# A change to a kernel

A Trainium2 kernel in Tile. Each change is traced through the code before it is run; then its result is given, and at the end why.

## The inputs

From the reference program:

~~~python
D_MODEL = 1024
BATCH = 1
SEQ = 1024
DEPTH = 1
CHUNK = 64
EPS = 1e-6
GLA_HEADS = 4
GLA_DK = 128
GLA_DV = 128
GLA_LOWRANK = 16
GLA_TAU = 16.0
GLA_QK = GLA_HEADS * GLA_DK
GLA_V = GLA_HEADS * GLA_DV
SGU_GROUPS = 4
SGU_GROUP_DIM = 128
SGU_BLOCK = 128
SGU_W = SGU_GROUPS * SGU_GROUP_DIM
PEER_HEADS = 8
PEER_DKEY = 256
PEER_NKEYS = 128
PEER_TOPK = 16
PEER_EXPERTS = PEER_NKEYS * PEER_NKEYS
PEER_TOKEN_BLOCK = 128
IN_COLS = (GLA_QK, GLA_QK, GLA_V, GLA_V, GLA_LOWRANK, SGU_W, SGU_W, D_MODEL, D_MODEL)
IN_WIDTH = sum(IN_COLS)
kernel_name = "hybrid_gla_sgu_peer_block"
_drawn_inputs = setup_inputs
def setup_inputs(seed: int = 0) -> dict:
    key = jax.random.key(seed)
    ks = jax.random.split(key, 24)
    f32 = jnp.float32
    L, D = DEPTH, D_MODEL
    nrm = lambda k, shape, scale: jax.random.normal(k, shape, f32) * scale
    return {
        "x": jax.random.normal(ks[0], (BATCH, SEQ, D), f32),
        "norm1_g": 1.0 + nrm(ks[1], (L, D), 0.02),
        "w_in": nrm(ks[2], (L, D, IN_WIDTH), D ** -0.5),
        "w_gate_up": nrm(ks[3], (L, GLA_LOWRANK, GLA_QK), GLA_LOWRANK ** -0.5),
        "b_gate": 1.0 + nrm(ks[4], (L, GLA_QK), 0.1),
        "gla_norm_g": 1.0 + nrm(ks[5], (L, GLA_V), 0.02),
        "sgu_ln_g": 1.0 + nrm(ks[6], (L, SGU_W), 0.02),
        "sgu_ln_b": nrm(ks[7], (L, SGU_W), 0.02),
        "sgu_w": nrm(ks[8], (L, SGU_GROUPS, SGU_BLOCK, SGU_BLOCK), 0.5 * SGU_BLOCK ** -0.5),
        "sgu_b": 1.0 + nrm(ks[9], (L, SGU_GROUPS, SGU_BLOCK), 0.02),
        "w_branch_a": nrm(ks[10], (L, GLA_V, D), GLA_V ** -0.5),
        "w_branch_b": nrm(ks[11], (L, SGU_W, D), SGU_W ** -0.5),
        "w_out": nrm(ks[12], (L, D, D), D ** -0.5),
        "norm2_g": 1.0 + nrm(ks[13], (L, D), 0.02),
        "peer_wq": nrm(ks[14], (L, D, PEER_HEADS * PEER_DKEY), D ** -0.5),
        "peer_k1": nrm(ks[15], (L, PEER_NKEYS, PEER_DKEY // 2), (PEER_DKEY // 2) ** -0.5),
        "peer_k2": nrm(ks[16], (L, PEER_NKEYS, PEER_DKEY // 2), (PEER_DKEY // 2) ** -0.5),
        "peer_u": nrm(ks[17], (L, PEER_EXPERTS, D), D ** -0.5),
        "peer_v": nrm(ks[18], (L, PEER_EXPERTS, D), PEER_HEADS ** -0.5),
        "final_g": 1.0 + nrm(ks[19], (D,), 0.02),
    }
def setup_inputs(seed=0):
    import zlib
    import numpy as np
    out = dict(_drawn_inputs(seed))
    spreads = {}
    factors = {'gla_norm_g': 64.664,
     'sgu_ln_g': 140.776,
     'sgu_ln_b': 138.804,
     'sgu_b': 65.345,
     'final_g': 22.737,
     'norm2_g': 20.09}
    for name, (base, spread) in spreads.items():
        noise = np.random.default_rng([zlib.crc32(name.encode()), seed]).standard_normal(out[name].shape)
        drawn = base * np.exp(spread * noise) if base else spread * noise
        out[name] = __import__('jax').numpy.asarray(drawn.astype(out[name].dtype))
    for name, factor in factors.items():
        out[name] = (out[name] * factor).astype(out[name].dtype)
    return out
~~~

## The kernel

This version passes the check below. Parts that the changes do not touch are left out, as marked.

~~~python
from contextlib import ExitStack
import concourse.bass as bass
import concourse.tile as tile
from concourse.ap import dram_disjoint_views
from concourse import mybir
from concourse.masks import make_identity
from concourse._compat import with_exitstack
F32 = mybir.dt.float32
F32R = mybir.dt.float32r
BF16 = mybir.dt.bfloat16
I32 = mybir.dt.int32
U32 = mybir.dt.uint32
AF = mybir.ActivationFunctionType
ALU = mybir.AluOpType
AX = mybir.AxisListType
SYNC = mybir.DependencyInfo(mybir.DependencyClass.Sync, mybir.DependencyReason.DATA)
NOSYNC = mybir.DependencyInfo(mybir.DependencyClass.NoSync, mybir.DependencyReason.DATA)
PSUM = bass.MemoryType.PSUM
DRAM = bass.MemoryType.DRAM
P = 128
T = 1024
D = 1024
DC = D // P
NBLK = T // P
EPS = 1e-6
HEADS = 8
TOPK = 16
HK = HEADS * TOPK
NEG = -3.0e38
GROUPS = ("ddd", "dd", "ggg")
HEAD = 38
GSTART = 12
RATE_U0 = .7
SPREAD = 2
GI = 3
GVB = 6
GUB = 3
WZB = 2
ARB = 2
GB_ = 3
RAWB = 3
UAHEAD = 2
VAHEAD = 3
ROWV = 1
RATE_TOPK = 0.9
WRB = 3
RATE_SCAT = 2.5
RATE_ZERO = 0.4
RATE_GATHER = 0.75
RECTS = ((0, 1, 16), (1, 3, 8), (4, 4, 4), (8, 8, 1))
NCAND = sum(na * nb for _, na, nb in RECTS)
CH_SV, CH_K, CH_V, CH_R, CH_SU, CH_Q, CH_GA, CH_GB = 0, 4, 8, 12, 16, 20, 24, 32
@with_exitstack
def block_kernel(ctx: ExitStack, tc: tile.TileContext, a, out):
    nc = tc.nc
    kinds = "".join(GROUPS)
    DB = [b for b in range(NBLK) if kinds[b] == "d"]
    GB = [b for b in range(NBLK) if kinds[b] == "g"]
    NB = len(DB)
    TB = NB * P
    const = ctx.enter_context(tc.tile_pool(name="const", bufs=1))
    keep = ctx.enter_context(tc.tile_pool(name="keep", bufs=1))
    dram = ctx.enter_context(tc.tile_pool(name="dram", bufs=1, space=DRAM))
    pmm = ctx.enter_context(tc.tile_pool(name="pmm", bufs=4, space=PSUM))
    fx0 = ctx.enter_context(ExitStack())
    pools = {"sm": fx0.enter_context(tc.tile_pool(name="psm", bufs=4, space=PSUM))}
    fr = fx0.enter_context(tc.tile_pool(name="fr", bufs=1))
    tkx = ctx.enter_context(ExitStack())
    kd = tkx.enter_context(tc.tile_pool(name="kd", bufs=1, side="right"))
    tk = tkx.enter_context(tc.tile_pool(name="tk", bufs=1, side="right"))
    ident = const.tile([P, P], F32, name="ident")
    make_identity(nc, ident)
    iota_f = const.tile([P, TOPK], F32, name="iota_f")
    nc.gpsimd.iota(iota_f, pattern=[[1, TOPK]], base=0, channel_multiplier=0,
                   allow_small_or_imprecise_dtypes=True)
    h_d = [dram.tile([P, D], F32, name=f"h_d{b}") for b in range(NBLK)]
    n2_d = [dram.tile([P, D], F32, name=f"n2_d{b}") for b in range(NBLK)]
    s_d = [dram.tile([P, 2 * HEADS, P], F32, name=f"s_d{b}") for b in range(NBLK)]
    idx_f, gate = {}, {}
    for b in range(NBLK):
        idx_f[b] = (fr if b in DB else keep).tile([P, HK], F32, name=f"idx_f{b}")
        gate[b] = (kd if b in DB else keep).tile([P, HK], F32, name=f"gate{b}")
    g_d = {b: dram.tile([P * P, P], F32, name=f"g_d{b}") for b in DB}
    g_v = {b: dram_disjoint_views(g_d[b], TOPK) for b in DB}
    col = const.tile([P, 1], F32, name="col")
    nc.gpsimd.iota(col, pattern=[[0, 1]], base=0, channel_multiplier=1, allow_small_or_imprecise_dtypes=True)
    ZW = 256
    zero = fr.tile([P, ZW], F32, name="zero")
    nc.vector.memset(zero, 0.0)
    state0 = fr.tile([P, 4, P], F32, name="state", tag="state", bufs=2)
    nc.vector.memset(state0, 0.0)
    S = {"state": state0}
    last = {}
    def paced(ins):
        if "pe" in last:
            tc.add_manual_dep(ins.ins, last["pe"].name, SYNC, reason="pace")
        return ins.ins
    def queued(ins, engine):
        if engine in last:
            tc.add_manual_dep(ins.ins, last[engine].name, NOSYNC, reason="pace")
    def mm_ps(name):
        t = pmm.tile([P, 512], F32, name=name, tag="mm")
        return t
    def sm_ps(name):
        t = pools["sm"].tile([P, 512], F32, name=name, tag="sm")
        return t
    def rstd_of(pool, ss, scale, n, name):
        v = pool.tile([P, n], F32, name=name + "v", tag=name + "v", bufs=2)
        nc.vector.tensor_scalar(v, ss, scale, EPS, op0=ALU.mult, op1=ALU.add)
        i = pool.tile([P, n], I32, name=name + "i", tag=name + "i", bufs=2)
        nc.vector.tensor_scalar(i, v.bitcast(I32), 1, None, op0=ALU.arith_shift_right)
        r = pool.tile([P, n], F32, name=name + "r", tag=name + "r", bufs=2)
        nc.vector.tensor_scalar(r.bitcast(I32), i, -1.0, float(0x5f3759df), op0=ALU.mult, op1=ALU.add)
        q = pool.tile([P, n], F32, name=name + "q", tag=name + "q", bufs=2)
        for _ in range(3):
            nc.vector.tensor_tensor(q, r, r, op=ALU.mult)
            nc.vector.scalar_tensor_tensor(q, q, -0.5, v, op0=ALU.mult, op1=ALU.mult)
            nc.vector.scalar_tensor_tensor(r, q, 1.5, r, op0=ALU.add, op1=ALU.mult)
        return r
    def square_half(pool, ss, x, half, junk):
        nc.scalar.activation(junk, x[:, half * 512:(half + 1) * 512], AF.Square, accum_out=ss[:, half:half + 1])
    def ss_tile(pool, name):
        return pool.tile([P, 2], F32, name=name + "ss", tag=name + "ss", bufs=3)
    def rstd_rows(pool, ss, name):
        s1 = pool.tile([P, 1], F32, name=name + "s1", tag=name + "s1", bufs=2)
        nc.vector.tensor_tensor(s1, ss[:, 0:1], ss[:, 1:2], op=ALU.add)
        return rstd_of(pool, s1, 1.0 / D, 1, name)
    def scale_rows(o, x, r, g):
        for half in range(2):
            hs = slice(half * 512, (half + 1) * 512)
            nc.vector.scalar_tensor_tensor(o[:, hs], x[:, hs], r, g[:, hs], op0=ALU.mult, op1=ALU.mult)
    def transpose_split(src, hi, lo, nch):
        for c0 in range(0, nch, 4):
            ps = sm_ps("tp")
            for c in range(4):
                nc.tensor.transpose(ps[:, c * P:(c + 1) * P], src[:, (c0 + c) * P:(c0 + c + 1) * P], ident)
            pv = ps.rearrange("p (c t) -> p c t", c=4)
            nc.scalar.activation(hi[:, c0:c0 + 4, :], pv, AF.Copy)
            nc.vector.tensor_tensor(lo[:, c0:c0 + 4, :], pv, hi[:, c0:c0 + 4, :].bitcast(F32), op=ALU.subtract)
    kT = const.tile([P, 2, P], F32, name="kT")
    wgb = fr.tile([17, 512], F32, name="wgb")
    wga = wgb
    mask = fr.tile([P, P], F32, name="mask")
    nc.gpsimd.iota(mask, pattern=[[-1, P]], base=0, channel_multiplier=1,
                   allow_small_or_imprecise_dtypes=True)
    nc.vector.tensor_scalar(mask, mask, 0.0, None, op0=ALU.is_gt)
    nc.vector.memset(mask[64:128, 0:64], 0.0)
    ind = fr.tile([P, 2], F32, name="ind")
    nc.vector.memset(ind, 0.0)
    nc.vector.memset(ind[0:64, 0:1], 1.0)
    nc.vector.memset(ind[64:128, 1:2], 1.0)
    def bcast_row(pool, src, n, name, tag=None, bufs=1):
        t = pool.tile([P, n], F32, name=name, tag=tag or name, bufs=bufs)
        nc.sync.dma_start(t, src.to_broadcast([P, n]))
        return t
    wal = fr.tile([P, DC, 16], F32, name="wal")
    wsp = fr.tile([P, 4, P], F32, name="wsp")
    lnT = fr.tile([P, 2, 4], F32, name="lnT")
    sgb = fr.tile([P, 512], F32, name="sgb")
    gout = fr.tile([P, 512], F32, name="gout")
    def load_constants():
# ... lines 162 to 168 left out
        ones = fr.tile([P, P], F32, name="ones")
# ... lines 170 to 178 left out
    def front_all(groups, pump, after_group):
        TGM = max(len(g) for g in groups) * P
        fx = ExitStack()
        fp = fx.enter_context(tc.tile_pool(name="fp", bufs=1))
        wp = fx.enter_context(tc.tile_pool(name="wp", bufs=2))
        wk = fx.enter_context(tc.tile_pool(name="wk", bufs=2))
        def load_w(src, c0, n):
            hi = wp.tile([P, DC, n * P], F32R, name="whi", tag="whi")
            lo = wp.tile([P, DC, n * P], F32R, name="wlo", tag="wlo")
            for j in range(n):
                raw = wp.tile([P, DC, P], F32, name="wraw", tag="wraw", bufs=WRB)
                nc.sync.dma_start(raw, src[c0 + j])
                sl = slice(j * P, (j + 1) * P)
                nc.scalar.activation(hi[:, :, sl], raw, AF.Copy)
                nc.vector.tensor_tensor(lo[:, :, sl], raw, hi[:, :, sl].bitcast(F32), op=ALU.subtract)
            return hi, lo
        def mm3(ps, lh, ll, rh, rl, n, stop=True):
            for c in range(n):
                nc.tensor.matmul(ps, lh(c), rh(c), start=c == 0, stop=False)
                nc.tensor.matmul(ps, lh(c), rl(c), start=False, stop=False)
                mm = nc.tensor.matmul(ps, ll(c), rh(c), start=False, stop=stop and c == n - 1)
            last["pe"] = mm.ins
            pump(n * 3 * ps.shape[-1] / 2400.0)
        def pair(name, tag, n, TG):
            hi = fp.tile([P, n, TGM], F32R, name=name + "h", tag=tag + "h")
            lo = fp.tile([P, n, TGM], F32R, name=name + "l", tag=tag + "l")
            return hi[:, :, :TG], lo[:, :, :TG]
        def proj_nat(G, src, c0, evac, m):
            mh, ml = m
            for half in range(2):
                hi, lo = load_w(src, c0 + 2 * half, 2)
                for b in range(G["nb"]):
                    bl = slice(b * P, (b + 1) * P)
                    ps = mm_ps("pn")
                    mm3(ps[:, :256], lambda c: mh[:, c, bl], lambda c: ml[:, c, bl],
                        lambda c: hi[:, c, :], lambda c: lo[:, c, :], DC)
                    evac(b, slice(half * 256, (half + 1) * 256), ps[:, :256])
        def proj_tr(G, src, c0, n, evac, m):
            mh, ml = m
            TG = G["TG"]
            for c2 in range(0, n, 2):
                hi, lo = load_w(src, c0 + c2, 2)
                for j in range(2):
                    sl = slice(j * P, (j + 1) * P)
                    ps = mm_ps("pt")
                    mm3(ps[:, :TG], lambda c: hi[:, c, sl], lambda c: lo[:, c, sl],
                        lambda c: mh[:, c, :], lambda c: ml[:, c, :], DC)
                    evac(c2 + j, ps[:, :TG])
        def w5(name):
            t = wk.tile([P, 512], F32, name=name, tag="w5", bufs=4)
            return t
        def per_block(G, name, tag):
            return [fp.tile([P, 512], F32, name=name, tag=f"{tag}{b}") for b in range(G["nb"])]
        def sq():
            t = wk.tile([P, 512], F32, name="sq", tag="sq", bufs=1)
            return t
        def norm1_load(G):
            G["kv"] = []
            for b in range(G["nb"]):
                x = fp.tile([P, D], F32, name="kv", tag=f"kv{b}")
                t0 = (G["g0"] + b) * P
                nc.sync.dma_start(x, a["x"][t0:t0 + P, :])
                G["kv"].append(x)
                if b == 0:
                    G["g1"] = bcast_row(fp, a["g1"], D, "g1", "grow")
        def norm1_rows(G, b):
            x = G["kv"][b]
            ss = ss_tile(wk, "r1")
            for half in range(2):
                square_half(wk, ss, x, half, sq())
            scale_rows(x, x, rstd_rows(wk, ss, "r1"), G["g1"])
        def norm1_tr(G):
            G["n1"] = pair("n1", "nA", DC, G["TG"])
            for b in range(G["nb"]):
                bl = slice(b * P, (b + 1) * P)
                transpose_split(G["kv"][b], G["n1"][0][:, :, bl], G["n1"][1][:, :, bl], DC)
        def sv_proj(G):
            G["sv"] = per_block(G, "sv", "s")
            proj_nat(G, a["wt"], CH_SV, lambda b, sl, ps: nc.scalar.activation(
                G["sv"][b][:, sl], ps, AF.Gelu_apprx_tanh), G["n1"])
        def sgu_block(G, b):
            sv, su, (ybh, ybl) = G["sv"][b], G["su"], G["yb"]
            st = wk.tile([P, 6], F32, name="st", tag="st")
            nc.vector.bn_stats(st, sv)
            mv = wk.tile([P, 2], F32, name="mv", tag="mv")
            nc.vector.bn_aggr(mv, st)
            r = rstd_of(wk, mv[:, 1:2], 1.0, 1, "rv")
            vn = w5("vn")
            nc.vector.tensor_scalar(vn, sv, mv[:, 0:1], r, op0=ALU.subtract, op1=ALU.mult)
            ps = sm_ps("mix")
            t = w5("yb")
            for g in range(4):
                gs = slice(g * P, (g + 1) * P)
                nc.tensor.matmul(ps[:, gs], vn[:, gs], wsp[:, g, :], start=True, stop=True)
                nc.vector.scalar_tensor_tensor(t[:, gs], ps[:, gs], lnT[:, 0, g:g + 1], sgb[:, gs],
                                               op0=ALU.mult, op1=ALU.add)
            bl = slice(b * P, (b + 1) * P)
            yb = t.rearrange("p (g t) -> p g t", g=4)
            nc.vector.tensor_tensor(yb, yb, su[:, :, bl], op=ALU.mult)
            nc.scalar.activation(ybh[:, :, bl], yb, AF.Copy)
            nc.vector.tensor_tensor(ybl[:, :, bl], yb, ybh[:, :, bl].bitcast(F32), op=ALU.subtract)
        def decay_block(G, b):
            bl = slice(b * P, (b + 1) * P)
            zp = sm_ps("zp")
            nc.tensor.matmul(zp, G["alr"][:, bl], wga, start=True, stop=True)
            la = w5("la")
            nc.scalar.activation(la, zp, AF.Abs)
            nc.scalar.activation(la, la, AF.Exp, scale=-1.0)
            return zp, la
        def decay_ln(zp, la):
            nc.scalar.activation(la, la, AF.Ln, bias=1.0)
            nc.vector.scalar_tensor_tensor(la, zp, 0.0, la, op0=ALU.min, op1=ALU.subtract)
        def decay_rest(G, b, la):
            sp = sm_ps("sp")
            nc.tensor.matmul(sp, mask, la, start=True, stop=True)
            nc.scalar.activation(G["kd"][b], sp, AF.Exp, scale=1.0 / 16.0)
            tp = sm_ps("tot")
            for h in range(4):
                nc.tensor.matmul(tp[:, h * 2:h * 2 + 2], la[:, h * P:(h + 1) * P], ind, start=True, stop=True)
            dec = fp.tile([P, 8], F32, name="dec", tag=f"dec{b}")
            nc.scalar.activation(dec, tp[:, 0:8], AF.Exp, scale=1.0 / 16.0)
            G["dec"].append(dec)
        def state_block(G, b):
            kd, vv, dec = G["kd"][b], G["vv"][b], G["dec"][b]
            op = sm_ps("op")
            for ch in range(2):
                c64 = slice(ch * 64, ch * 64 + 64)
                kv = sm_ps("kv")
                for h in range(4):
                    nc.tensor.matmul(kv[:, h * P:(h + 1) * P], kd[c64, h * P:(h + 1) * P],
                                     vv[c64, h * P:(h + 1) * P], start=True, stop=True)
                new = fr.tile([P, 4, P], F32, name="state", tag="state", bufs=2)
                for h in range(4):
                    nc.vector.scalar_tensor_tensor(new[:, h, :], S["state"][:, h, :],
                                                   dec[:, h * 2 + ch:h * 2 + ch + 1],
                                                   kv[:, h * P:(h + 1) * P], op0=ALU.mult, op1=ALU.add)
                S["state"] = new
                for h in range(4):
                    nc.tensor.matmul(op[c64, h * P:(h + 1) * P],
                                     G["qT"][:, h, b * P + ch * 64:b * P + ch * 64 + 64], new[:, h, :],
                                     start=True, stop=True)
            ss = wk.tile([P, 4], F32, name="oss", tag="oss")
            on = vv
            for h in range(4):
                nc.scalar.activation(on[:, h * P:(h + 1) * P], op[:, h * P:(h + 1) * P], AF.Square,
                                     accum_out=ss[:, h:h + 1])
            r = rstd_of(wk, ss, 1.0 / P, 4, "ro")
            for h in range(4):
                hs = slice(h * P, (h + 1) * P)
                nc.scalar.activation(on[:, hs], op[:, hs], AF.Copy, scale=r[:, h:h + 1])
        def branches(G):
            TG, nb, n1 = G["TG"], G["nb"], G["n1"]
            su = fp.tile([P, 4, TGM], F32, name="su", tag="q")
            G["su"] = su[:, :, :TG]
            proj_tr(G, a["wt"], CH_SU, 4, lambda c, ps: nc.scalar.activation(
                G["su"][:, c, :], ps, AF.Gelu_apprx_tanh), n1)
            alr = fp.tile([17, TGM], F32, name="alr")
            nc.vector.memset(alr, 1.0)
            wah = wp.tile([P, DC, P], F32R, name="wah", tag="whi")
            wall = wp.tile([P, DC, P], F32R, name="wall", tag="wlo")
            nc.scalar.activation(wah, n1[0][:, :, 0:P].bitcast(F32), AF.Copy, scale=0.0)
            nc.scalar.activation(wall, n1[0][:, :, 0:P].bitcast(F32), AF.Copy, scale=0.0)
            nc.scalar.activation(wah[:, :, 0:16], wal, AF.Copy)
            nc.vector.tensor_tensor(wall[:, :, 0:16], wal, wah[:, :, 0:16].bitcast(F32), op=ALU.subtract)
            ps = mm_ps("pa")
            mm3(ps[:, :TG], lambda c: wah[:, c, :], lambda c: wall[:, c, :],
                lambda c: n1[0][:, c, :], lambda c: n1[1][:, c, :], DC)
            nc.scalar.activation(alr[0:16, :TG], ps[0:16, :TG], AF.Copy)
            G["alr"], G["dec"] = alr, []
            kv = [fp.tile([P, D], F32, name="kv", tag=f"kv{b}") for b in range(nb)]
            G["kd"] = [t[:, 0:512] for t in kv]
            G["vv"] = [t[:, 512:1024] for t in kv]
            G["yb"] = pair("yb", "yb", 4, TG)
            zl = [decay_block(G, b) for b in range(nb)]
            for zp, la in zl:
                decay_ln(zp, la)
            for b in range(nb):
                decay_rest(G, b, zl[b][1])
            for b in range(nb):
                sgu_block(G, b)
            proj_nat(G, a["wt"], CH_V, lambda b, sl, ps: nc.scalar.activation(G["vv"][b][:, sl], ps, AF.Copy), n1)
            proj_nat(G, a["wt"], CH_K, lambda b, sl, ps: nc.vector.tensor_tensor(
                G["kd"][b][:, sl], G["kd"][b][:, sl], ps, op=ALU.mult), n1)
            qT = fp.tile([P, 4, TGM], F32, name="qT", tag="q")
            G["qT"] = qT
            proj_tr(G, a["wt"], CH_Q, 4, lambda c, ps: nc.scalar.activation(
                qT[:, c, :TG], ps, AF.Copy, scale=float(P) ** -0.5), n1)
            for b in range(nb):
                state_block(G, b)
            G["rs"] = per_block(G, "rs", "s")
            def r_evac(b, sl, ps):
                th = wk.tile([P, 256], F32, name="th", tag="th")
                nc.scalar.activation(th, ps, AF.Tanh, scale=0.5)
                rs = G["rs"][b][:, sl]
                nc.vector.scalar_tensor_tensor(rs, th, 1.0, ps, op0=ALU.add, op1=ALU.mult)
                nc.vector.tensor_tensor(rs, rs, gout[:, sl], op=ALU.mult)
            proj_nat(G, a["wt"], CH_R, r_evac, n1)
            G["ya"] = pair("ya", "ya", 4, TG)
            for b in range(nb):
                bl = slice(b * P, (b + 1) * P)
                nc.vector.tensor_tensor(G["vv"][b], G["vv"][b], G["rs"][b], op=ALU.mult)
                transpose_split(G["vv"][b], G["ya"][0][:, :, bl], G["ya"][1][:, :, bl], 4)
        def merge(G, nxt):
            TG, nb, n1 = G["TG"], G["nb"], G["n1"]
            (yah, yal), (ybh, ybl) = G["ya"], G["yb"]
            mh, ml = pair("m", "nB", DC, TG)
            if nxt:
                norm1_load(nxt)
            for c2 in range(0, DC, 2):
                tgs = {}
                for br, base in ((0, CH_GA), (1, CH_GB)):
                    def g_evac(j, ps):
                        tg = wk.tile([P, TGM], F32, name="tg", tag="tg", bufs=6)
                        nc.scalar.activation(tg[:, :TG], ps, AF.Tanh, scale=0.5)
                        tgs[br, j] = tg[:, :TG]
                    proj_tr(G, a["wt"], base + c2, 2, g_evac, n1)
                wh, wl = load_w(a["wab"], c2, 2)
                for j in range(2):
                    sl = slice(j * P, (j + 1) * P)
                    for br, yh, yl in ((0, yah, yal), (1, ybh, ybl)):
                        pb = mm_ps("pb")
                        mm3(pb[:, :TG], lambda c: wh[:, br * 4 + c, sl], lambda c: wl[:, br * 4 + c, sl],
                            lambda c: yh[:, c, :], lambda c: yl[:, c, :], 4)
                        tg = tgs[br, j]
                        nc.vector.scalar_tensor_tensor(tg, tg, 1.0, pb[:, :TG], op0=ALU.add, op1=ALU.mult)
                    u0, u1 = tgs[0, j], tgs[1, j]
                    nc.vector.tensor_tensor(u0, u0, u1, op=ALU.add)
                    nc.scalar.activation(mh[:, c2 + j, :], u0, AF.Copy)
                    nc.vector.tensor_tensor(ml[:, c2 + j, :], u0, mh[:, c2 + j, :].bitcast(F32),
                                            op=ALU.subtract)
                if nxt and c2 < 2 * nxt["nb"]:
                    norm1_rows(nxt, c2 // 2)
            if nxt:
                norm1_tr(nxt)
            g2 = bcast_row(fp, a["g2"], D, "g2", "grow")
            ht = [fp.tile([P, D], F32, name="ht", tag=("yah", "yal", "ybh")[b]) for b in range(nb)]
            for b in range(nb):
                t0 = (G["g0"] + b) * P
                nc.sync.dma_start(ht[b], a["x"][t0:t0 + P, :])
            ss = [ss_tile(wk, "r2") for b in range(nb)]
            for q2 in range(2):
                def o_evac(b, sl, ps):
                    hs = ht[b][:, q2 * 512 + sl.start:q2 * 512 + sl.stop]
                    nc.vector.scalar_tensor_tensor(hs, ps, 0.5, hs, op0=ALU.mult, op1=ALU.add)
                    if sl.start:
                        square_half(wk, ss[b], ht[b], q2, sq())
                proj_nat(G, a["wo"], 4 * q2, o_evac, (mh, ml))
            for b in range(nb):
                nc.sync.dma_start(h_d[G["g0"] + b], ht[b])
                scale_rows(ht[b], ht[b], rstd_rows(wk, ss[b], "r2"), g2)
                nc.sync.dma_start(n2_d[G["g0"] + b], ht[b])
            if nxt:
                sv_proj(nxt)
            G["n2"] = pair("n2", "nB", DC, TG)
            for b in range(nb):
                bl = slice(b * P, (b + 1) * P)
                transpose_split(ht[b], G["n2"][0][:, :, bl], G["n2"][1][:, :, bl], DC)
        def queries(G):
            TG, nb = G["TG"], G["nb"]
            late = []
            def scores():
                c, qp = late.pop(0)
                sps = sm_ps("sps")
                for b in range(nb):
                    nc.tensor.matmul(sps[:, b * P:(b + 1) * P], qp[:, b * P:(b + 1) * P], kT[:, c % 2, :],
                                     start=True, stop=True)
                sc = wk.tile([P, TGM], F32, name="sc", tag="tg", bufs=6)
                nc.scalar.activation(sc[:, :TG], sps[:, :TG], AF.Copy)
                for b in range(nb):
                    nc.sync.dma_start(s_d[G["g0"] + b][:, c, :], sc[:, b * P:(b + 1) * P])
            def q_evac(c, ps):
                qp = wk.tile([P, TGM], F32, name="qp", tag="tg", bufs=6)
                nc.scalar.activation(qp[:, :TG], ps, AF.Copy)
                if late:
                    scores()
                late.append((c, qp))
            proj_tr(G, a["wq"], 0, 2 * HEADS, q_evac, G["n2"])
            scores()
        Gs, g0 = [], 0
        for ks in groups:
            Gs.append({"g0": g0, "nb": len(ks), "TG": len(ks) * P})
            g0 += len(ks)
        norm1_load(Gs[0])
        for b in range(Gs[0]["nb"]):
            norm1_rows(Gs[0], b)
        norm1_tr(Gs[0])
        sv_proj(Gs[0])
        load_constants()
        for n, G in enumerate(Gs):
            branches(G)
            merge(G, Gs[n + 1] if n + 1 < len(Gs) else None)
            queries(G)
            after_group(G)
        return fx
    def top16(v, ix, s):
        n = s.shape[-1]
        nc.vector.max(v[:, 0:8], s)
        nc.vector.max_index(ix[:, 0:8], v[:, 0:8], s)
        s2 = tk.tile([P, P], F32, name="s2")
        nc.vector.match_replace(out=s2[:, :n], in_to_replace=v[:, 0:8], in_values=s, imm_value=NEG)
        nc.vector.max(v[:, 8:16], s2[:, :n])
        nc.vector.max_index(ix[:, 8:16], v[:, 8:16], s2[:, :n])
    def topk_steps(b):
        vals = tk.tile([P, HK], F32, name="vals")
        pos = tk.tile([P, HK], U32, name="pos")
        ix = tk.tile([P, 2, HK], U32, name="ix")
        for h in range(HEADS):
            hs = slice(h * TOPK, (h + 1) * TOPK)
            s = tk.tile([P, 2, P], F32, name="s")
            nc.sync.dma_start(s, s_d[b][:, 2 * h:2 * h + 2, :])
            v = tk.tile([P, 2, TOPK], F32, name="v")
            for half in range(2):
                top16(v[:, half, :], ix[:, half, hs], s[:, half, :])
            cd = tk.tile([P, NCAND], F32, name="cd")
# ... lines 493 to 503 left out
        xi = tk.tile([P, 2, HK], BF16, name="xi")
# ... lines 505 to 508 left out
        ab = tk.tile([P, 2, HK], F32, name="ab")
# ... lines 510 to 513 left out
        y = tk.tile([P, HK], F32, name="y")
        z = tk.tile([P, HK], F32, name="z")
# ... lines 516 to 523 left out
        for h0 in range(0, HEADS, nh):
            hk = slice(h0 * TOPK, (h0 + nh) * TOPK)
            for half in range(2):
                eq = tk.tile([P, nh, TOPK, TOPK], BF16, name="eq")
# ... lines 528 to 541 left out
        sm = tk.tile([P, HEADS], F32, name="sm")
        nc.vector.tensor_reduce(sm, g, axis=AX.X, op=ALU.add)
        rc = tk.tile([P, HEADS], F32, name="rc")
# ... lines 545 to 547 left out
    def zero_fill():
        for b in DB:
            gv = g_d[b].rearrange("(p r) t -> p (r t)", p=P)
            for q in range(16):
                n = P * P // 16
                paced(nc.sync.dma_start(gv[:, q * n:(q + 1) * n].rearrange("p (r e) -> p r e", e=ZW),
                                        zero.unsqueeze(1).to_broadcast([P, n // ZW, ZW])))
                yield 1.5
    def scatter_steps(b, sx):
        before = []
        for h in range(HEADS):
            adds = []
            for k in range(TOPK):
# ... lines 561 to 564 left out
                if k == 0:
                    for x in before:
                        tc.add_manual_dep(add, x.name, SYNC, reason="adds of the head before")
                else:
                    tc.add_manual_dep(add, adds[0].name, NOSYNC, reason="behind the first add of the head")
                adds.append(add)
                yield 1.12
            before = adds
    def finish(pool, b, x, fg, junk):
        ss = ss_tile(pool, "rf")
        for half in range(2):
            square_half(pool, ss, x, half, junk[:, half * 512:(half + 1) * 512])
        scale_rows(x, x, rstd_rows(pool, ss, "rf"), fg)
        nc.sync.dma_start(out[b * P:(b + 1) * P, :], x)
    def gather_steps(gat):
        ws, iTs, iis, wz = {}, {}, {}, []
        def start_v():
            gv = pools["gatv"]
            for r in range(WZB):
                wz.append(gv.tile([P, 4, 64], F32, name=f"wz{r}"))
                nc.vector.memset(wz[r], 0.0)
            for b in GB:
                tp = sm_ps("wtp")
                nc.tensor.transpose(tp[:, 0:P], idx_f[b], ident)
                iTs[b] = gv.tile([P, P], I32, name=f"iT{b}")
                nc.scalar.activation(iTs[b], tp[:, 0:P], AF.Copy)
            pools["fg"] = bcast_row(gv, a["gf"], D, "fg")
        def u_steps(b):
            ii = gat.tile([P, HK], I32, name="ii", bufs=2)
            nc.vector.tensor_copy(ii, idx_f[b])
            n2 = gat.tile([P, D], F32, name="gn2")
            nc.sync.dma_start(n2, n2_d[b])
            hv = gat.tile([P, HK], F32, name="hv", bufs=2)
            us = []
            def dot():
                u, k = us.pop(0)
                queued(nc.vector.scalar_tensor_tensor(u, u, 1.0, n2, op0=ALU.mult, op1=ALU.mult,
                                                      accum_out=hv[:, k:k + 1]), "dve")
            iis[b] = ii
            for k in range(HK):
                u = gat.tile([P, D], F32, name="gu", bufs=GUB)
# ... lines 606 to 611 left out
            def rest():
                while us:
                    dot()
                w = gat.tile([P, HK], F32, name="w")
                nc.scalar.activation(w, hv, AF.Gelu_apprx_tanh)
                nc.vector.tensor_tensor(w, w, gate[b], op=ALU.mult)
                if b in GB[len(GB) - ROWV:]:
                    ws[b] = w
                    return
                tp = sm_ps("wtp")
                nc.tensor.transpose(tp[:, 0:P], w, ident)
                wT = gat.tile([P, 32, 4], F32, name="wT", bufs=2)
# ... lines 624 to 627 left out
        def v_rows(b):
            ws[b]()
            w = ws[b]
            acc = gat.tile([P, D], F32, name="racc", tag="gu", bufs=GUB)
            nc.sync.dma_start(acc, h_d[b])
            vs = []
            def add():
                v, k = vs.pop(0)
                queued(nc.vector.scalar_tensor_tensor(acc, v, w[:, k:k + 1], acc, op0=ALU.mult, op1=ALU.add), "dve")
            for k in range(HK):
                v = pools["gatv"].tile([P, D], F32, name="gv", bufs=GVB)
# ... lines 639 to 646 left out
            finish(gat, b, acc, pools["fg"], pools["gatv"].tile([P, D], F32, name="gv", bufs=GVB))
            yield 0
        def v_steps(b):
            acc = pools["gv"].tile([P, 2, 512], F32, name="gacc")
            def weights(r):
                if r == 0:
                    ws[b]()
                z = wz[r % WZB]
                queued(nc.scalar.activation(z[:, :, 31:32], ws[b][:, r, :].unsqueeze(2), AF.Copy), "act")
            def products(r, vs):
                z = wz[r % WZB]
                for dh in range(2):
                    for g in range(4):
                        queued(nc.tensor.matmul(acc[32 * g:32 * g + 32, dh, :], z[:, g, 31 - r:63 - r],
                                                vs[g][:, dh * 512:(dh + 1) * 512], start=r == 0, stop=r == 31,
                                                tile_position=(0, 32 * g)), "pe")
            prev = None
            for r in range(32):
                vs = []
                for g in range(4):
                    if g == 2:
                        weights(r)
                    v = pools["gatv"].tile([P, D], F32, name="gv", bufs=GVB)
# ... lines 670 to 679 left out
            res = gat.tile([P, D], F32, name="gres", tag="gu", bufs=GUB)
# ... lines 681 to 690 left out
        for n, b in enumerate(GB):
            its = [v_rows(b) if b in GB[len(GB) - ROWV:] else v_steps(b)] + [u_steps(c) for c in GB[n + 1:n + 2]]
            while its:
                for it in list(its):
# ... lines 695 to 699 left out
    class Queue:
        def __init__(self, rate, turns=False):
            self.its, self.rate, self.credit, self.turns = [], rate, 0.0, turns
            queues.append(self)
        def run(self, us):
            self.credit = min(self.credit, 0.0) + us * self.rate if not self.its else self.credit + us * self.rate
            while self.its and self.credit > 0:
                c = next(self.its[0], None)
                if c is None:
                    self.its.pop(0)
                else:
                    self.credit -= c
                    if self.turns:
                        self.its.append(self.its.pop(0))
    def pump(us):
        for q in queues:
            q.run(us)
    def drain():
        while any(q.its for q in queues):
            pump(10.0)
    def dense(pump, start_u, start_v):
        TP = TB // 2 if TB > 512 else TB
        NP = TB // TP
        with tc.tile_pool(name="dn", bufs=1) as dn:
            nh = dn.tile([P, DC, TB], F32R, name="dnh")
            nl = dn.tile([P, DC, TB], F32R, name="dnl")
            acc = [dn.tile([P, D], F32, name=f"dacc{b}") for b in range(NB)]
            for bb in range(NB):
                tag, bufs = (("raw", RAWB), ("vh", GI))[bb // RAWB]
                n2 = dn.tile([P, D], F32, name="dn2", tag=tag, bufs=bufs)
# ... lines 730 to 732 left out
            def split(dst, src):
                n = 2 if dst == "u" else GI
                hi = dn.tile([P, D], F32R, name=dst + "h", tag=dst + "h", bufs=n)
                lo = dn.tile([P, D], F32R, name=dst + "l", tag=dst + "l", bufs=n)
                raw = dn.tile([P, D], F32, name="raw", bufs=RAWB)
                last["load"] = nc.sync.dma_start(raw, src).ins
                nc.scalar.activation(hi, raw, AF.Copy)
                nc.vector.tensor_tensor(lo, raw, hi.bitcast(F32), op=ALU.subtract)
                return hi, lo
            a_d = [dram.tile([P, TB], F32, name=f"a_d{i}") for i in range(HEAD)]
            def h_phase(i):
                uh, ul = split("u", a["ut"][i])
                A = dn.tile([P, TB], F32, name="A", bufs=2)
                for p in range(NP):
# ... lines 747 to 755 left out
                    last["act"] = nc.scalar.activation(A[:, ts_], ps[:, :TP], AF.Gelu_apprx_tanh).ins
                return A
            def gated(n, i, A):
                G = dn.tile([P, NB, P], F32, name="G", bufs=GB_)
                for s in range(NB):
                    ld = nc.sync.dma_start(G[:, s], g_d[DB[s]][i * P:(i + 1) * P, :])
                    if n < 2:
                        tc.add_manual_dep(ld.ins, last["load"].name, NOSYNC, reason="behind the loads that need no gates")
                ah = dn.tile([P, TB], F32R, name="ah", bufs=GI + 1)
                al = dn.tile([P, TB], F32R, name="al", bufs=GI + 1)
                nc.vector.tensor_tensor(A, A, G.rearrange("p s t -> p (s t)"), op=ALU.mult)
                last["act"] = nc.scalar.activation(ah, A, AF.Copy).ins
                nc.vector.tensor_tensor(al, A, ah.bitcast(F32), op=ALU.subtract)
                return ah, al
            def v_phase(group, done=lambda b: None):
                for b in range(NB):
# ... lines 772 to 800 left out
            for n, i in enumerate(order):
                if i < HEAD:
                    A = dn.tile([P, TB], F32, name="Ar", bufs=ARB)
                    nc.sync.dma_start(A, a_d[i])
                else:
                    A = h_phase(i)
# ... lines 807 to 814 left out
            v_phase(prev, lambda b: finish(dn, DB[b], acc[b], fg,
                                           dn.tile([P, D], F32, name="fj", tag="raw", bufs=RAWB)))
    def topk_then_scatter(bs):
        for b in bs:
            yield from topk_steps(b)
            sx = kd.tile([P, HK], I32, name="sx", tag="sx", bufs=NB)
            nc.vector.tensor_scalar(sx, idx_f[b], float(P), col, op0=ALU.mult, op1=ALU.add)
            q_scat.its.append(scatter_steps(b, sx))
    q_topk, q_scat, q_gat = Queue(RATE_TOPK), Queue(RATE_SCAT, turns=True), Queue(RATE_GATHER)
    topk_done = set()
    def topk_only(b):
        yield from topk_steps(b)
        topk_done.add(b)
    def after_group(G):
        bs = range(G["g0"], G["g0"] + G["nb"])
        q_topk.its.append(topk_then_scatter([b for b in bs if b in DB]))
        q_topk.its.extend(topk_only(b) for b in bs if b in GB)
    q_zero = Queue(RATE_ZERO)
    q_zero.its.append(zero_fill())
    fx = front_all(GROUPS, pump, after_group)
    fx.close()
    fx0.close()
    with tc.tile_pool(name="psm2", bufs=2, space=PSUM) as psm, \
            tc.tile_pool(name="pgv", bufs=1, space=PSUM) as pgv:
        pools["sm"], pools["gv"] = psm, pgv
        q_topk.rate, q_gat.rate = 1.0, RATE_U0
        gat = ctx.enter_context(tc.tile_pool(name="gat", bufs=1))
        def start_u():
            while GB[0] not in topk_done:
                q_topk.run(3.0)
            q_gat.its.append(gather_steps(gat))
        def start_v():
            while q_topk.its:
                q_topk.run(10.0)
            tkx.close()
            pools["gatv"] = ctx.enter_context(tc.tile_pool(name="gatv", bufs=1, side="right"))
# ... lines 851 to 853 left out
def layouts(i):
    import numpy as np
    def c(x):
        return np.ascontiguousarray(x)
    def chunks(w):
        n = w.shape[1] // P
        return c(w.reshape(DC, P, n, P).transpose(2, 1, 0, 3))
    r = {k: np.asarray(v) for k, v in i.items()}
    w = r["w_in"][0]
# ... lines 863 to 865 left out
    u = r["peer_u"][0]
    return {
        "x": c(r["x"][0]),
        "wt": wt,
# ... lines 870 to 886 left out
def kernel(**inputs):
# ... lines 888 to 891 left out
    for name, x in layouts(inputs).items():
        arrays["in_" + name] = x
        args[name] = nc.dram_tensor("in_" + name, x.shape, mybir.dt.from_np(x.dtype), kind="ExternalInput").ap()
    y = nc.dram_tensor("out_y", (T, D), F32, kind="ExternalOutput").ap()
    with tile.TileContext(nc, schedule_with_timeline_sim=True) as tc:
        block_kernel(tc, args, y)
    r = run_bass_kernel_spmd(nc, [arrays], core_ids=[0])
    return r.results[0]["out_y"].reshape(1, T, D)
~~~

## The check

Each version is built for the chip and then run in the instruction-level simulator with its race detector on. The run must end, and the outputs must be finite and agree with the reference within bounds. A version can fail by a data race, a semaphore race, a deadlock, NaN or inf, wrong values, a read of memory that it has not written, or a refusal by the build. The simulator fills memory that was never written with NaN and refuses most reads of bytes that still belong to an earlier tile. Tile gives a tile its slot at its first write; tiles of one tag take their slots in the order in which the code first writes them, while other ready work may be reordered; a deadlock over slots is found when the kernel is built.

## Change 1, to the kernel above

~~~diff
--- before.py
+++ after.py
@@ -27,7 +27,7 @@
 TOPK = 16
 HK = HEADS * TOPK
 NEG = -3.0e38
-GROUPS = ("ddd", "dd", "ggg")
+GROUPS = ("dddd", "dggg")
 HEAD = 38
 GSTART = 12
 RATE_U0 = .7
@@ -44,6 +44,7 @@
 ROWV = 1
 RATE_TOPK = 0.9
 WRB = 3
+TGB = 5
 RATE_SCAT = 2.5
 RATE_ZERO = 0.4
 RATE_GATHER = 0.75
@@ -84,7 +85,7 @@
     g_v = {b: dram_disjoint_views(g_d[b], TOPK) for b in DB}
     col = const.tile([P, 1], F32, name="col")
     nc.gpsimd.iota(col, pattern=[[0, 1]], base=0, channel_multiplier=1, allow_small_or_imprecise_dtypes=True)
-    ZW = 256
+    ZW = 128
     zero = fr.tile([P, ZW], F32, name="zero")
     nc.vector.memset(zero, 0.0)
     state0 = fr.tile([P, 4, P], F32, name="state", tag="state", bufs=2)
@@ -105,13 +106,13 @@
         t = pools["sm"].tile([P, 512], F32, name=name, tag="sm")
         return t
     def rstd_of(pool, ss, scale, n, name):
-        v = pool.tile([P, n], F32, name=name + "v", tag=name + "v", bufs=2)
+        v = pool.tile([P, n], F32, name=name + "v", tag="nv", bufs=2)
         nc.vector.tensor_scalar(v, ss, scale, EPS, op0=ALU.mult, op1=ALU.add)
-        i = pool.tile([P, n], I32, name=name + "i", tag=name + "i", bufs=2)
+        i = pool.tile([P, n], I32, name=name + "i", tag="ni", bufs=2)
         nc.vector.tensor_scalar(i, v.bitcast(I32), 1, None, op0=ALU.arith_shift_right)
-        r = pool.tile([P, n], F32, name=name + "r", tag=name + "r", bufs=2)
+        r = pool.tile([P, n], F32, name=name + "r", tag="nr", bufs=4)
         nc.vector.tensor_scalar(r.bitcast(I32), i, -1.0, float(0x5f3759df), op0=ALU.mult, op1=ALU.add)
-        q = pool.tile([P, n], F32, name=name + "q", tag=name + "q", bufs=2)
+        q = pool.tile([P, n], F32, name=name + "q", tag="nq", bufs=2)
         for _ in range(3):
             nc.vector.tensor_tensor(q, r, r, op=ALU.mult)
             nc.vector.scalar_tensor_tensor(q, q, -0.5, v, op0=ALU.mult, op1=ALU.mult)
@@ -224,18 +225,17 @@
                     mm3(ps[:, :TG], lambda c: hi[:, c, sl], lambda c: lo[:, c, sl],
                         lambda c: mh[:, c, :], lambda c: ml[:, c, :], DC)
                     evac(c2 + j, ps[:, :TG])
-        def w5(name):
-            t = wk.tile([P, 512], F32, name=name, tag="w5", bufs=4)
-            return t
         def per_block(G, name, tag):
-            return [fp.tile([P, 512], F32, name=name, tag=f"{tag}{b}") for b in range(G["nb"])]
+            pairs = [fp.tile([P, 2, 512], F32, name=name, tag=f"{tag}{b}") for b in range(0, G["nb"], 2)]
+            return [pairs[b // 2][:, b % 2, :] for b in range(G["nb"])]
         def sq():
-            t = wk.tile([P, 512], F32, name="sq", tag="sq", bufs=1)
+            t = wk.tile([P, 512], BF16, name="sq", tag="sq", bufs=1)
             return t
         def norm1_load(G):
             G["kv"] = []
+            xq = fp.tile([P, 2, D], F32, name="xq", tag="q")
             for b in range(G["nb"]):
-                x = fp.tile([P, D], F32, name="kv", tag=f"kv{b}")
+                x = xq[:, b, :] if b < 2 else fp.tile([P, D], F32, name="xs", tag=f"s{2 * b - 4}")
                 t0 = (G["g0"] + b) * P
                 nc.sync.dma_start(x, a["x"][t0:t0 + P, :])
                 G["kv"].append(x)
@@ -263,10 +263,10 @@
             mv = wk.tile([P, 2], F32, name="mv", tag="mv")
             nc.vector.bn_aggr(mv, st)
             r = rstd_of(wk, mv[:, 1:2], 1.0, 1, "rv")
-            vn = w5("vn")
+            vn = G["scr"][:, 4 + b % 2, :]
             nc.vector.tensor_scalar(vn, sv, mv[:, 0:1], r, op0=ALU.subtract, op1=ALU.mult)
             ps = sm_ps("mix")
-            t = w5("yb")
+            t = G["scr"][:, 6 + b % 2, :]
             for g in range(4):
                 gs = slice(g * P, (g + 1) * P)
                 nc.tensor.matmul(ps[:, gs], vn[:, gs], wsp[:, g, :], start=True, stop=True)
@@ -281,7 +281,7 @@
             bl = slice(b * P, (b + 1) * P)
             zp = sm_ps("zp")
             nc.tensor.matmul(zp, G["alr"][:, bl], wga, start=True, stop=True)
-            la = w5("la")
+            la = G["scr"][:, b, :]
             nc.scalar.activation(la, zp, AF.Abs)
             nc.scalar.activation(la, la, AF.Exp, scale=-1.0)
             return zp, la
@@ -345,7 +345,9 @@
                 lambda c: n1[0][:, c, :], lambda c: n1[1][:, c, :], DC)
             nc.scalar.activation(alr[0:16, :TG], ps[0:16, :TG], AF.Copy)
             G["alr"], G["dec"] = alr, []
-            kv = [fp.tile([P, D], F32, name="kv", tag=f"kv{b}") for b in range(nb)]
+            kvt = fp.tile([P, nb, D], F32, name="kv", tag="nBh")
+            kv = [kvt[:, b, :] for b in range(nb)]
+            G["scr"] = fp.tile([P, 8, 512], F32, name="scr", tag="nBl")
             G["kd"] = [t[:, 0:512] for t in kv]
             G["vv"] = [t[:, 512:1024] for t in kv]
             G["yb"] = pair("yb", "yb", 4, TG)
@@ -367,7 +369,7 @@
                 state_block(G, b)
             G["rs"] = per_block(G, "rs", "s")
             def r_evac(b, sl, ps):
-                th = wk.tile([P, 256], F32, name="th", tag="th")
+                th = G["scr"][:, b, sl]
                 nc.scalar.activation(th, ps, AF.Tanh, scale=0.5)
                 rs = G["rs"][b][:, sl]
                 nc.vector.scalar_tensor_tensor(rs, th, 1.0, ps, op0=ALU.add, op1=ALU.mult)
@@ -388,7 +390,7 @@
                 tgs = {}
                 for br, base in ((0, CH_GA), (1, CH_GB)):
                     def g_evac(j, ps):
-                        tg = wk.tile([P, TGM], F32, name="tg", tag="tg", bufs=6)
+                        tg = wk.tile([P, TGM], F32, name="tg", tag="tg", bufs=TGB)
                         nc.scalar.activation(tg[:, :TG], ps, AF.Tanh, scale=0.5)
                         tgs[br, j] = tg[:, :TG]
                     proj_tr(G, a["wt"], base + c2, 2, g_evac, n1)
@@ -411,7 +413,7 @@
             if nxt:
                 norm1_tr(nxt)
             g2 = bcast_row(fp, a["g2"], D, "g2", "grow")
-            ht = [fp.tile([P, D], F32, name="ht", tag=("yah", "yal", "ybh")[b]) for b in range(nb)]
+            ht = [fp.tile([P, D], F32, name="ht", tag=("yah", "yal", "ybh", "ybl")[b]) for b in range(nb)]
             for b in range(nb):
                 t0 = (G["g0"] + b) * P
                 nc.sync.dma_start(ht[b], a["x"][t0:t0 + P, :])
@@ -442,12 +444,12 @@
                 for b in range(nb):
                     nc.tensor.matmul(sps[:, b * P:(b + 1) * P], qp[:, b * P:(b + 1) * P], kT[:, c % 2, :],
                                      start=True, stop=True)
-                sc = wk.tile([P, TGM], F32, name="sc", tag="tg", bufs=6)
+                sc = wk.tile([P, TGM], F32, name="sc", tag="tg", bufs=TGB)
                 nc.scalar.activation(sc[:, :TG], sps[:, :TG], AF.Copy)
                 for b in range(nb):
                     nc.sync.dma_start(s_d[G["g0"] + b][:, c, :], sc[:, b * P:(b + 1) * P])
             def q_evac(c, ps):
-                qp = wk.tile([P, TGM], F32, name="qp", tag="tg", bufs=6)
+                qp = wk.tile([P, TGM], F32, name="qp", tag="tg", bufs=TGB)
                 nc.scalar.activation(qp[:, :TG], ps, AF.Copy)
                 if late:
                     scores()
~~~

### Trace

1. The hunks, in order.
   - GROUPS: three groups become `("dddd", "dggg")`, so TGM goes from 384 to 512.
   - TGB = 5 is added and replaces 6 buffers on `tg`.
   - ZW goes from 256 to 128.
   - `rstd_of`: tags are shared as nv, ni, nr (4 bufs) and nq.
   - `w5` goes. `per_block` gives pairs on tags s0 and s2. `sq` is BF16.
   - `norm1_load`: x goes in `xq` (tag q) and in `xs` (tags s0, s2).
   - `sgu_block`, `decay_block`, `r_evac`: scratch becomes slices of `G["scr"]`.
   - `branches`: kv goes on tag nBh, scr on tag nBl.
   - `merge`: the fourth `ht` goes on ybl.
   - `queries`: sc and qp use TGB.

2. Blocks. `kinds` is "dddddggg" before and after, so DB = 0..4, GB = 5..7 and NB = 5 stay. What changes is that block 4 now shares the last group with 5, 6 and 7.

3. PSUM width. `ps[:, :TG]` is 512 fp32 = 2048 bytes, one bank, which the Trainium skill's PSUM page allows for one matmul. `decay_block` keeps four `zp` alive in "sm" with bufs=4. `decay_ln` reads all four before the first `sp` is needed. This closes.

4. zero_fill. `gv` has 16384 elements per partition and n = 1024. The view is 8 by 128, and the source is `[P, n // ZW, ZW]` = [128, 8, 128]. Shapes match.
   Are the zeros issued before the first add? Total cost is 5·16·1.5 = 120. Group 0 pumps 40 chunks at 24·512/2400 = 5.12 (205), plus 5 for wal, 41 for wab, 41 for wo, 82 for wq and 20 for the next sv. That is about 394 µs, and at rate 0.4 it gives 158 of credit. All are issued before group 0's top-k is queued.

5. rstd_of. Each r is read (`scale_rows`, `vn`, the four Copy scales) before the next call writes its v. Four slots of 32 bytes hold n = 1 and n = 4. No slot waits on later code. The BF16 `sq` is written and never read; `accum_out` stays F32, and the Trainium skill's activation-table page says the accumulator adds fp32 results.

6. Tag q. The order is xq (2·4096 = 8192 bytes), su (4·2048 = 8192), qT, then the next xq. su is first written after `norm1_tr` read xq. qT comes after `sgu_block` read su. The next xq comes after `state_block` read qT. Tags s0 and s2 go xs(2), xs(3), then sv pairs, rs pairs, and the next xs after the last rs read in `branches`. `sv_proj(nxt)` follows `norm1_tr(nxt)`. This closes.

7. Tags nBh and nBl. kvt is 4·4096 = 16384 bytes, equal to the pair's 8·2048. kvt is last read by the `ya` transposes and scr by `r_evac`; m is first written later, in `merge`. n2 follows the wo products and is read in `queries`, before the next group's kvt. Inside scr, la uses rows 0..3, vn rows 4 and 5, t rows 6 and 7. `th` reuses rows 0..3 after `decay_rest` read la. The dependencies are on one tile and follow code order.

8. ht[3] on ybl. ybl's last reads are the `pb` products, before the loads of ht. The next group's yb is written after ht was transposed. `norm1_rows(nxt)` runs for c2 = 0, 2, 4, 6, so all four blocks get it, and g2 takes grow afterwards.

9. tg with five slots. Each c2 holds four. The fifth belongs to the next c2, and the sixth waits for u1 of j = 0, whose last read is already in the code. In `queries` the order is qp0, qp1, sc0, qp2, sc1; qp0 is finished at `scores()`. No cycle.

10. SBUF bytes, printed tiles only.
    - const 1632, keep 3072
    - fr 16960 (idx_f 2560, zero 512, state 4096, wgb 2048, mask 512, ind 32, wal 512, wsp 2048, lnT 32, sgb 2048, gout 2048, ones 512)
    - kd 5120, tk 6592 + 512·nh
    - fp 120960, wp 45056, wk 12096

    The sum is 211488 + 512·nh against 212992. The line that sets nh is left out. nh = 1 or 2 fits and nh = 4 does not, so the total cannot be closed. The small savings in the diff match a total just under the limit.

11. When does block 4's top-k run? `after_group(G)` is the last statement of the group loop, and it appends `topk_then_scatter([4])`. After the last group nothing pumps: `fx = front_all(...)`, `fx.close()`, `fx0.close()` follow directly. A generator runs no line until its first `next`. So every line of `topk_steps(4)` is issued after `fx0.close()`. Before the change, block 4 was in group 1 and its top-k was pumped in group 2.

12. Does that top-k touch a pool closed by then? `idx_f[b] = (fr if b in DB else keep).tile(...)`: 4 is in DB, so idx_f[4] is in `fr`, and `fr` was entered in `fx0`. The printed reader is `nc.vector.tensor_scalar(sx, idx_f[b], float(P), col, ...)`, inside the same generator, also after the close. The filling line is in the left-out part of `topk_steps`. No printed line outside it writes idx_f, so the first write comes after the close as well. `gate` and `sx` are in kd, which stays open until `start_v`; only idx_f is misplaced.

13. What follows from it? `fr` gives its bytes back at `fx0.close()`. `gat` and `dn` are opened next on the same side. The dn tiles (nh and nl alone take 2·20480 bytes) need the space that fx and fr held. A tile takes its slot at its first write, and its release depends on all its accessors. So the release of idx_f[4] waits on work written later in the code, while the first tiles of dn, written earlier, wait on that space. If the release is instead taken at the close, idx_f[4] has no slot left to take. Both forms are an unsatisfied slot or pool condition at build time.

14. Could the queue have run block 4 early? No: it is appended only after `queries` of the last group, on every schedule. Blocks 0..3 have about 370 µs of pump in group 1 at rate 0.9. Their top-k cost is in left-out lines, but any backlog would add to the same fault.

15. Weighing. Slot reuse, shapes, zero fill and tag rotation close. Space is tight and not fully summable. The fault met on every schedule is idx_f[4], first used after its pool is closed. The likeliest form is a deadlock over slots found at build; an outright refusal by the builder is next. A pass remains possible if the scheduler lets that late tile go first.

Verdict before the run: it deadlocks (chance of passing: 27 in 100).

### Result

The version deadlocked.

~~~text
DeadlockException: Deadlock detected!
Tile g2_9261 (needed by I-9262, InstDMACopy from kernel.py::155) is waiting for a slot of tag 'grow' of pool 'fp' (bufs=1); all of that tag's slots are held by g2_3046.
Tile r2ss_3059 (needed by I-3301, InstActivation from kernel.py::122) is waiting for a slot of tag 'r2ss' (without tag= or offset=, a tile's tag is its name) of pool 'wk' (bufs=3); all of that tag's slots are held by r2ss_3056, r2ss_3057, r2ss_3058.
Tile mv_5147 (needed by I-5148, InstBNStatsAggregate from kernel.py::264) is waiting for a slot of tag 'mv' (without tag= or offset=, a tile's tag is its name) of pool 'wk' (bufs=2); all of that tag's slots are held by mv_5081, mv_5114.
Tile whi_4082 (needed by I-4086, InstActivation from kernel.py::193) is waiting for a slot of tag 'whi' (without tag= or offset=, a tile's tag is its name) of pool 'wp' (bufs=2); all of that tag's slots are held by whi_3921, whi_3996.
Tile wraw_4174 (needed by I-4175, InstDMACopy from kernel.py::191) is waiting for a slot of tag 'wraw' (without tag= or offset=, a tile's tag is its name) of pool 'wp' (bufs=3); all of that tag's slots are held by wraw_4084, wraw_4088, wraw_4170.
If the tiles on a line above must be live at the same time, raise bufs= for their tag or give some of them another tag.
  line 898, in kernel: with tile.TileContext(nc, schedule_with_timeline_sim=True) as tc:
~~~

## Trying a fix

The fault is line two of the message: r2ss_3059 waits while r2ss_3056, 3057 and 3058 hold all three slots. In `merge`, `ss = [ss_tile(wk, "r2") for b in range(nb)]` makes one tile per block. At q2 = 0 `o_evac` writes column 0 of each; `rstd_rows` reads them only after q2 = 1. So nb tiles are live together. `GROUPS = ("dddd", "dggg")` raised nb to 4, but `ss_tile` kept `bufs=3`. The mv, whi, wraw and grow waits are later work held up behind it. The repair here is to supply four r2ss slots. The r1 and rf tiles finish one at a time, so two suffice. Steps 11 and 12 point to what may be a separate slip, not named by the message: idx_f[4] is first used after `fr` closes, so the patch also puts it beside its gate in `kd`.

~~~diff
--- before.py
+++ after.py
@@ -80,5 +80,5 @@
     idx_f, gate = {}, {}
     for b in range(NBLK):
-        idx_f[b] = (fr if b in DB else keep).tile([P, HK], F32, name=f"idx_f{b}")
+        idx_f[b] = (kd if b in DB else keep).tile([P, HK], F32, name=f"idx_f{b}")
         gate[b] = (kd if b in DB else keep).tile([P, HK], F32, name=f"gate{b}")
     g_d = {b: dram.tile([P * P, P], F32, name=f"g_d{b}") for b in DB}
@@ -122,5 +122,5 @@
         nc.scalar.activation(junk, x[:, half * 512:(half + 1) * 512], AF.Square, accum_out=ss[:, half:half + 1])
     def ss_tile(pool, name):
-        return pool.tile([P, 2], F32, name=name + "ss", tag=name + "ss", bufs=3)
+        return pool.tile([P, 2], F32, name=name + "ss", tag=name + "ss", bufs=4 if name == "r2" else 2)
     def rstd_rows(pool, ss, name):
         s1 = pool.tile([P, 1], F32, name=name + "s1", tag=name + "s1", bufs=2)
~~~

Four r2ss slots cover four live statistics. In wk, r1ss gives up the 32 bytes that r2ss gains. Moving idx_f shifts 2560 bytes from fr to kd, neutral in the front; kd stays open until `start_v` has emptied q_topk. The later phase carries those bytes only until then, and its printed tiles leave room. The remaining risks are left-out tiles, a space total that was already tight, and block 4's late top-k and scatters against left-out gate-load lines. Chance of passing: 72 in 100.

The patched version passed the check.

The run confirms that the two hunks together pass; the patched version was not run on a chip. The four `r2ss` slots cure the fault. The patch gives up one slot each of `r1ss` and `rfss`. No message shows the "separate slip" that the `idx_f` hunk is said to mend; that claim also rests on the left-out fill in `topk_steps`. That the other waits are "held up behind it" is likely, not shown. The forecast's room in the later phase rested partly on left-out lines.

## Why change 1 failed

A tag needs as many slots as it has tiles that must be live at once. Here that number is nb in code order, because each row statistic stays open across both `q2` passes. Likely, the single `sq` slot, filled in code order, also keeps the first block's second square behind the fourth block's first. In the passing kernel the largest group had three blocks, equal to `bufs=3`.

On a chip. The build stops while the instructions are being ordered, so no program exists and nothing reaches a chip.

The trace in hindsight. Deadlock was the right outcome, reached by a wrong cause: step 13 blamed idx_f[4]. The message names neither `idx_f` nor `fr`. Steps 12 and 13 leaned on the left-out fill in `topk_steps` and on a guess about pool release, so "The fault met on every schedule is idx_f[4]" in step 15 is not borne out. The pass does not show that the move to `kd` was needed.

Step 15's "Slot reuse, shapes, zero fill and tag rotation close" is false: `r2ss` needs 4 slots and has 3. Step 8 followed the fourth `ht` in the same function and never counted `ss` beside it. Step 14's "about 370 µs" is a little high: by step 4's figures group 1 pumps 36 chunks (184), 5, 41, 41 and 82, about 353 µs, since its sv ran in group 0's merge; nothing turns on it.

The pass also settles for this check the space doubt of step 10, with the bytes as the patch moved them, and the tag reuses of steps 5 to 9.

To carry over. When a change enlarges a group or block count, list every tile made once per block, small statistics included, and compare the number live until the last reader with the `bufs` of its tag, even in helpers the diff leaves alone.
